# A change to a kernel

A Trainium2 kernel in raw Bass. Each change is traced through the code before it is run; then its result is given, and at the end why.

## The inputs

From the reference program:

~~~python
D_MODEL = 1024
BATCH = 1
SEQ = 256
DEPTH = 2
HEAD_DIM = 64
MOBA_HEADS = D_MODEL // (2 * HEAD_DIM)
MOBA_BLOCK = 256
MOBA_TOPK = 3
NSA_HEADS = D_MODEL // (2 * HEAD_DIM)
NSA_KV_GROUPS = 2
NSA_HEADS_PER_GROUP = NSA_HEADS // NSA_KV_GROUPS
NSA_CMP_BLOCK = 32
NSA_CMP_STRIDE = 16
NSA_CMP_HIDDEN = 256
NSA_SLC_BLOCK = 64
NSA_TOPN = 16
NSA_WINDOW = 512
NSA_FORCE_SCORE = 1e6
FOX_HEADS = D_MODEL // HEAD_DIM
D_FF = 4 * D_MODEL
REL_BUCKETS = 32
REL_MAX_DISTANCE = 1024
QUERY_BLOCK = 128
SEQ_ALIGN = MOBA_BLOCK
RMS_EPS = 1e-5
NEG_INF = -1e30
MOBA_W = MOBA_HEADS * HEAD_DIM
NSA_W = NSA_HEADS * HEAD_DIM
NSA_KV_W = NSA_KV_GROUPS * HEAD_DIM
EVEN_SPLITS = (MOBA_W, MOBA_W, MOBA_W, NSA_W) + (NSA_KV_W,) * 6 + (3 * NSA_HEADS,)
EVEN_IN = sum(EVEN_SPLITS)
FOX_W = FOX_HEADS * HEAD_DIM
ODD_SPLITS = (FOX_W, FOX_W, FOX_W, FOX_HEADS)
ODD_IN = sum(ODD_SPLITS)
N_BIAS_HEADS = MOBA_HEADS + NSA_HEADS
DEPTH_2 = 1
D_MIX = D_MODEL
D_POOL = D_MIX // 2
Q_BLOCK = 128
def setup_inputs(seed=0):
    out = dict(first_inputs(seed))
    for name, value in second_inputs(seed + 1).items():
        if name != "x":
            out[name + "_2"] = value
    return out
def setup_inputs(seed=0):
    import zlib
    import numpy as np
    out = dict(_drawn_inputs(seed))
    spreads = {}
    factors = {'mix_norm': 5.207,
     'cmp_pos_k': 8.0,
     'final_norm': 2.842,
     'b_ada_2': 2.908,
     'g_ffn1_2': 7.293,
     'g_mix_2': 4.866,
     'pool_scale_2': 6.509,
     'g_ffn2_2': 7.564}
    for name, (base, spread) in spreads.items():
        noise = np.random.default_rng([zlib.crc32(name.encode()), seed]).standard_normal(out[name].shape)
        drawn = base * np.exp(spread * noise) if base else spread * noise
        out[name] = jnp.asarray(drawn.astype(out[name].dtype))
    for name, factor in factors.items():
        out[name] = (out[name] * factor).astype(out[name].dtype)
    return out
~~~

## The kernel

This version passes the check below. Parts that the changes do not touch are left out, as marked.

~~~python
from contextlib import ExitStack
from functools import partial
import numpy as np
import concourse.bass as bass
from concourse import mybir
F32 = mybir.dt.float32
F32R = mybir.dt.float32r
ALU = mybir.AluOpType
ACT = mybir.ActivationFunctionType
AX_X = mybir.AxisListType.X
P = 128
T = 256
TT = T // P
D = 1024
KT = D // P
HD = 64
# ... lines 17 to 19 left out
RING = 4
FF1 = 4096 // T
FF2 = 2816 // T
# ... lines 23 to 35 left out
FIRST = {}
# ... lines 37 to 49 left out
BANK_A = (0, 1, 3, 6)
BANK_B = (4, 7, 2, 5)
BANK_S, BANK_PT = 6, 3
# ... lines 53 to 55 left out
class Tick:
    def __init__(self, tag, j, u, part, parts):
        self.tag, self.j, self.u, self.part, self.parts = tag, j, u, part, parts
        self.s, self.t, self.pv, self.closed = [], [], [], []
        done = part + 1 if parts <= 2 or (tag.startswith("out") and j == 2) else part // 2 + 1
        self.halves = 2 * (self.u + 2) + (2 if parts == 1 else done)
# ... lines 62 to 93 left out
MLP_ORDER = [("A", 0), ("A", 1)] + [f for j in range(FF1 - 2) for f in (("F", j + 2), ("R", j))] + [("R", FF1 - 2), ("R", FF1 - 1)]
GLU_ORDER = ([("A", 0), ("A", 1)] + [f for j in range(FF2 - 1) for f in (("G", j + 1), ("U", j + 1), ("D", j))] + [("D", FF2 - 1)])
def spread(first, where):
    return {first + n: w for n, w in enumerate(where)}
# ... lines 98 to 130 left out
def build(nc, stream, ada, cols, x, c_row, rel_table, rel_pick, dil_bias, pool_mat, b_forget, final_norm, g_final, out):
    ctx = ExitStack()
    with ctx:
        base = [-(-nc.sbuf_base // 64) * 64]
        def place(name, shape, dt=F32, at=None):
            size = -(-int(np.prod(shape[1:])) * 4 // 64) * 64
            if at is None:
                at = base[0]
                base[0] += size
            return nc.alloc_sbuf_tensor_at(name, list(shape), dt, offset=at)
        def sem(name):
            return ctx.enter_context(nc.semaphore(name))
        raw_at = base[0]
# ... lines 144 to 151 stand in the diff
        k_at = base[0]
        k_two = place("k_two", [P, 8, 2, T], F32R)
        kl_at = base[0]
        k_lo2 = place("k_lo2", [P, 8, 2, T], F32R)
        TILE = 2 * T * 4
        hid_hi = place("hid_hi", [P, 3, 2 * T], F32R, at=q_at)
        hid_lo = place("hid_lo", [P, 3, 2 * T], F32R, at=q_at + 3 * TILE)
# ... lines 159 to 162 left out
        pcT = [place(f"pcT{c}", [16, 2, T], at=at_) for c, at_ in enumerate(
# ... lines 164 to 184 left out
        hid_act = place("hid_act", [P, 3, 2 * T], at=soft_at)
        hid_f = place("hid_f", [P, 2 * T], at=soft_at + 3 * TILE)
        shifted = place("shifted", [P, 4, 2, P], at=soft_at + 4 * TILE)
        rpick = place("rpick", [33, REL], at=soft_at)
        rrow = place("rrow", [16, REL], at=soft_at + 2048)
        fz = place("fz", [16, 4, T], at=soft_at)
# ... lines 191 to 196 stand in the diff
        kc = place("kc", [P, 2, 2, 16], F32R)
        vcmp = place("vcmp", [16, 2, HD])
        hidc = place("hidc", [P, 2, 2, 32])
        hidc_e = place("hidc_e", [P, 2, 2, 32])
        pc = place("pc", [P, 16, 16])
        low = place("low", [P, CMP_COL + 16])
# ... lines 203 to 228 left out
        ps = [ctx.enter_context(nc.psum_tensor(f"bank{i}", [P, 512], F32)) for i in range(8)]
# ... lines 230 to 236 left out
        raw_landed = [sem(f"raw_landed{i}") for i in range(RING)]
# ... lines 238 to 244 left out
        unit_used = sem("unit_used")
# ... lines 246 to 302 left out
        act_feat = sem("act_feat")
# ... lines 304 to 308 left out
        hid_ready = sem("hid_ready")
        fz_done = sem("fz_done")
        wf_ready = sem("wf_ready")
        fz_taken = sem("fz_taken")
        fz_exp = sem("fz_exp")
        cum_ready = sem("cum_ready")
        cum_stored = sem("cum_stored")
        c_landed = sem("c_landed")
        silu_ready = sem("silu_ready")
# ... lines 318 to 323 stand in the diff
        row_landed = sem("row_landed")
        u_taken = sem("u_taken")
        pooled_done = sem("pooled_done")
        pooled_taken = sem("pooled_taken")
        y_done = sem("y_done")
        y_hi = sem("y_hi")
# ... lines 330 to 347 left out
        TILES = {"even": [(4, 0, 0), (5, 0, T), (6, 1, 0), (7, 1, T)] + [(m, m % 2, 0) for m in range(4)],
# ... lines 349 to 366 left out
        STACKS = {("kskw", 0): (5, True, 4), ("nq0", 0): (4, False, 4), ("nq1", 0): (5, False, 6),
# ... lines 368 to 372 left out
        STACK_NO = {key: n_ for n_, key in enumerate(STACKS)}
        NORMS = ["mix0", "mlp0", "mix1", "mlp1", "gf1", "gmix", "gf2", "last"]
        NORM = {n: 2 * i for i, n in enumerate(NORMS)}
        TURN = {n: 8 * i for i, n in enumerate(NORMS)}
        TURN_BANKS = {n: (BANK_B if "mix" in n else BANK_A,) * 2 for n in NORMS}
        TURN_BANKS["gf1"] = (BANK_B, BANK_A)
        EPS = {n: (1e-5 if n in ("mix0", "mlp0", "mix1", "mlp1") else 1e-6) for n in NORM}
        EPS_FINAL = 1e-5
        SHIFTS = {"gf1": 0, "gmix": 4, "gf2": 8}
        SUMS = {n: 3 * i for i, n in enumerate(["out_even", "mlp0", "out_fox", "mlp1", "glu0", "out_dil", "glu1"])}
# ... lines 383 to 393 stand in the diff
                return range(0)
            (first, last), j0, n = ADA_OF[name], *{"mlp0": (2, FF1 - 2), "mlp1": (2, FF1 - 4), "glu0": (1, FF2 - 3)}[name]
            return range(first + (last - first) * min(j - j0, n) // n, first + (last - first) * min(j - j0 + 1, n) // n)
        block = ctx.enter_context(nc.Block())
        @block.sync
        def _(sp):
            sp.dma_start(h[:, 0, :], x[0:P, :]).then_inc(x_landed[0], 16)
            for part in range(2):
                part_ = slice(HALF * part, HALF * part + HALF)
                sp.dma_start(raw[:, 0, part_], stream[0][:, part_]).then_inc(first_landed[part], 16)
            sp.dma_start(h[:, 1, :], x[P:T, :]).then_inc(x_landed[1], 16)
            for u in range(1, N_UNITS):
                if u >= RING:
                    sp.wait_ge(unit_used, u - RING + 1)
# ... lines 408 to 411 left out
                sp.dma_start(raw[:, u % RING, :], stream[u]).then_inc(raw_landed[u % RING], 16)
                if u in (RING - 1, RING + 1):
                    half = (u - RING + 1) // 2
                    sp.dma_start(cmpw[:, half, :], stream[N_UNITS + half]).then_inc(cmp_landed[half], 16)
            for t in range(TT):
                for k in range(2):
                    half = slice(512 * k, 512 * k + 512)
# ... lines 419 to 421 left out
        def wait_raw(engine, u, part):
            if u == 0:
                engine.wait_ge(first_landed[part], 16)
            else:
                engine.wait_ge(raw_landed[u % RING], 16 * (u // RING + (u % RING != 0)))
        @block.gpsimd
        def _(pool):
            def zeros(tiles, before):
                pool.memset(k_lo2[HD:P, tiles, 0, :].bitcast(F32), 0.0).then_inc(zeros_ready, 1)
                pool.wait_ge(zeros_ready, before + 1)
                pool.memset(k_lo2[0:HD, tiles, 1, :].bitcast(F32), 0.0).then_inc(zeros_ready, 1)
                pool.wait_ge(zeros_ready, before + 2)
            def scale(first, last):
                for i in range(first, last):
                    pool.wait_ge(weight_ready, i + 1)
                    for t, lo, hi in ((1, 0, 256), (0, 256, 384)):
                        p_ = prob[:, i % 4, lo:hi]
                        ins = pool.tensor_scalar(p_, p_, wgt[:, 2 * i + t:2 * i + t + 1], 1.0, ALU.mult, ALU.mult)
# ... lines 440 to 456 left out
            pool.wait_ge(unit_used, 3)
            pool.dma_start(rel_band[:, HEADS:16, :], bass.AP(rel_dram, HEADS * (REL + 1), [[1, P], [REL + 1, HEADS], [1, T]])).then_inc(rel_landed[0], 16)
            pool.wait_ge(unit_used, FIRST["kskw"])
            pool.dma_start(rel_band[:, 0:HEADS, :], bass.AP(rel_dram, 0, [[1, P], [REL + 1, HEADS], [1, T]])).then_inc(rel_landed[1], 16)
            scale(*EVEN)
            pool.wait_ge(bank_turned, TURN["mlp0"] + 8)
# ... lines 463 to 465 left out
            pool.wait_ge(ada_done, ADA_OF["mlp0"][1])
# ... lines 467 to 470 left out
            for c in range(4):
                if c > 0:
                    pool.wait_ge(unit_used, FIRST["qk_fox"] + c - 1)
                pool.dma_start(cum_row[:, 4 * c:4 * c + 4, :], bass.AP(cum_dram, 4 * c * T, [[0, P], [T, 4], [1, T]])).then_inc(cum_landed[c], 16)
            scale(*FOX)
            pool.wait_ge(bank_turned, TURN["mlp1"] + 8)
# ... lines 477 to 479 left out
            pool.tensor_tensor(gate_row[:, :], row[:, :], row[:, :], ALU.mult).then_inc(gain_squared, 1)
# ... lines 481 to 489 left out
        def _(act):
            steps = [0]
            def chain(ins):
                steps[0] += 1
                ins.then_inc(act_step, 1)
                act.wait_ge(act_step, steps[0])
            halves = [0]
            def round_half():
                if halves[0] < 2 * N_UNITS:
# ... lines 499 to 501 left out
                    nc.scalar.activation(w_hi[:, u % RING, part_], raw[:, u % RING, part_], ACT.Copy).then_inc(hi_ready, 1)
                    halves[0] += 1
            def advance(upto):
                while halves[0] < 2 * min(upto, N_UNITS):
# ... lines 506 to 510 left out
                    nc.scalar.activation(w_hi[:, u % RING, :], raw[:, u % RING, :], ACT.Copy).then_inc(hi_ready, 2)
# ... lines 512 to 515 left out
            def sums_of_squares(name, t):
# ... lines 517 to 519 left out
                for k in range(2):
# ... lines 521 to 526 left out
                    nc.scalar.activation(tok[:, t, half], h[:, t, half], ACT.Square, scale=1.0 / 32, accum_out=accum).then_inc(sumsq, 1)
            def root(name, t):
                act.wait_ge(mean_ready, 2 * NORMS.index(name) + t + 1)
# ... lines 530 to 533 left out
            def turned(name, t, gain, shift=None):
                m = TURN[name] + 4 * t
                ts = slice(t * P, (t + 1) * P)
                for c in range(4):
# ... lines 538 to 543 left out
                    for k in range(2):
                        kt = 2 * c + k
                        src = ps[TURN_BANKS[name][t][c]][:, k * P:(k + 1) * P]
# ... lines 547 to 556 left out
            def scale(name):
                act.wait_ge(inv_ready, NORM[name] + 1)
                inv = fin[:, 0, 12:13] if name == "gf1" else stat[:, 7, 0:1]
                for k in range(2):
                    half = slice(512 * k, 512 * k + 512)
                    nc.scalar.activation(tok[:, 0, half], h[:, 0, half], ACT.Copy, scale=inv).then_inc(rows_scaled_act, 1)
# ... lines 563 to 571 left out
            def stack(key):
                bank, keys, tile = STACKS[key]
                act.wait_ge(unit_used, FIRST[key[0]] + key[1] + 1)
# ... lines 575 to 579 left out
                for b in range(2):
                    src = ps[bank][HD * b:HD * b + HD, :].rearrange("p (a b) -> p a b", a=2)
# ... lines 582 to 585 left out
            def pairs(v):
                act.wait_ge(unit_used, FIRST["kcvc"] + 1)
                for g in range(2):
                    src = ps[4][HD * g:HD * g + HD, v * T:(v + 1) * T]
# ... lines 590 to 592 left out
            def values(kind, which):
                act.wait_ge(unit_used, FIRST[V_PHASE[kind]] + 4)
                for t, bank, w, c0 in [value_moves(kind)[k] for k in which]:
                    nc.scalar.activation(v_cols(kind, t, c0, w), ps[bank][:, 0:w], ACT.Copy).then_inc(values_act, 1)
            def take_gate(j, banks):
                for n in range(2):
                    act.wait_ge(gate_done, 2 * j + n + 1)
                    nc.scalar.activation(gate_row[:, 512 * n:512 * n + 512], ps[banks[n]][:, :],
                                         ACT.Copy, scale=(1.0 if j == 1 else 0.5)).then_inc(gate_taken, 1)
            def mixer(kind, ticks, extras):
                prev = None
                for tick in ticks:
# ... lines 605 to 608 left out
                    if halves[0] < tick.halves:
                        round_half()
                    for j in tick.t:
                        if j % 2 == 0:
# ... lines 613 to 615 left out
                            nc.scalar.activation(probT[:, j % 4, :], ps[BANK_PT][:, 0:SW], ACT.Copy).then_inc(probsT_act, 1)
# ... lines 617 to 626 left out
                    if prev is not None:
                        for n in prev.closed:
                            m, bank, c0 = TILES[kind][n]
# ... lines 630 to 633 left out
                            nc.scalar.activation(q_two[:, m, 0, :], ps[bank][:, c0:c0 + T], ACT.Copy).then_inc(tile_hi, 1)
                    prev = tick
            def begin(name, gates=None):
                u0 = FIRST[name]
                gated = gates is not None
                width = T if gated else 2 * T
                for t in range(TT):
                    if t == 0:
                        act.wait_ge(rows_done, BEGIN[name] + 1)
                    else:
                        act.wait_ge(unit_used, u0 + 2)
                    nc.scalar.activation(hid_act[:, 1 + t, 0:width], ps[BEGIN_BANKS[t]][:, 0:width],
                                         ACT.Silu if gated else ACT.Relu).then_inc(row_act, 1)
                    if t == 0:
                        for half in range(4):
                            round_half()
                if gated:
                    take_gate(gates, (3, 6))
# ... lines 652 to 657 stand in the diff
                silu_of_c(1 if name == "mlp0" else 2)
                for n, (kind, j) in enumerate(MLP_ORDER[:-1]):
# ... lines 660 to 667 stand in the diff
                for n, (kind, j) in enumerate(GLU_ORDER[:-1]):
# ... lines 669 to 676 stand in the diff
            act.dma_start(par[:, 0:COLS["pool_scale"]], cols[:, 0:COLS["pool_scale"]]).then_inc(norms_landed, 16)
            act.dma_start(par[:, COLS["pool_scale"]:N_COLS], cols[:, COLS["pool_scale"]:N_COLS]).then_inc(par_landed, 16)
            act.wait_ge(dve_step, 1)
            squares("mix0", 0)
            round_half()
            round_half()
# ... lines 683 to 688 left out
            nc.scalar.activation(rrow[:, :], ps[6][0:16, 0:REL], ACT.Copy).then_inc(rel_rows_sb, 1)
# ... lines 690 to 692 left out
            def even_extras(tick):
                if tick.at("kcvc", 0, 0):
                    act.wait_ge(unit_used, FIRST["v_even"] + 4)
# ... lines 696 to 701 left out
                for v, where in enumerate((("nq1", 0, 2), ("qm0", 0, 3))):
                    if tick.at(*where):
                        act.wait_ge(cmp_used, 2 * v + 2)
                        nc.scalar.activation(hid_e[:, v, :], ps[(2, 7)[v]][HD:HD + 30, 0:256], ACT.Copy).then_inc(hidden_half, 1)
                for v, where in enumerate((("qm0", 0, 0), ("km0", 0, 2))):
# ... lines 707 to 710 left out
                if tick.at("qm0", 0, 2):
                    act.wait_ge(ck_done, 1)
                    nc.scalar.activation(kc[:, :, 0, 0:15], ps[2][:, 0:32].rearrange("p (g n) -> p g n", g=2)[:, :, 0:15],
                                         ACT.Copy).then_inc(kc_hi, 1)
# ... lines 715 to 717 left out
                if tick.at("km1", 0, 3):
                    act.wait_ge(cv_done, 1)
                    nc.scalar.activation(vcmp[0:15, :, :], ps[7][0:15, 256:384], ACT.Copy).then_inc(vcmp_ready, 1)
                for c, where in enumerate(CT_AT):
                    if tick.at(*where):
                        act.wait_ge(cprobsT, c + 1)
                        nc.scalar.activation(pcT[c][0:15, :, :], ps[(2, 2, 2, 7)[c]][0:15, :].rearrange("p (a b) -> p a b", a=2),
                                             ACT.Copy).then_inc(cprobsT_sb, 1)
            mixer("even", EVEN_TICKS, even_extras)
            norm_turn("mlp0", pc_("mlp0", KT))
            mlp("mlp0")
# ... lines 729 to 748 left out
            def dil_extras(tick):
# ... lines 750 to 752 left out
                if tick.at("qk_dil", 0, 0):
                    act.wait_ge(unit_used, FIRST["uv_dil"] + 4)
                    for t in range(TT):
                        nc.scalar.activation(u_rows[:, t, :], ps[BANK_A[2 * t]][:, :], ACT.Copy).then_inc(u_taken, 1)
                if tick.at("qk_dil", 0, 1):
                    for c in range(2):
                        act.wait_ge(pooled_done, c + 1)
                        nc.scalar.activation(pooledT[:, 2 * c:2 * c + 2, :], ps[(7, 2)[c]][:, :].rearrange("p (g t) -> p g t", g=2),
                                             ACT.Copy).then_inc(pooled_taken, 1)
# ... lines 762 to 773 left out
            for t in range(TT):
# ... lines 775 to 777 left out
                nc.scalar.activation(tok[:, t, 0:512], ada_raw[:, t, 0:512], ACT.Copy, scale=stat[:, 7, t:t + 1]).then_inc(out_ready_act, 1)
        @block.vector
        def _(dve):
            steps = [0]
            def chain(ins):
                steps[0] += 1
                ins.then_inc(dve_step, 1)
                dve.wait_ge(dve_step, steps[0])
            halves = [0]
            def rest_half():
                if halves[0] < 2 * N_UNITS:
                    u, part = halves[0] // 2, halves[0] % 2
                    dve.wait_ge(hi_ready, halves[0] + 1)
                    part_ = slice(HALF * part, HALF * part + HALF)
                    nc.vector.tensor_tensor(w_lo[:, u % RING, part_], raw[:, u % RING, part_], w_hi[:, u % RING, part_].bitcast(F32),
                                            ALU.subtract).then_inc(lo_ready, 1)
                    halves[0] += 1
            def advance(upto):
                while halves[0] < 2 * min(upto, N_UNITS):
# ... lines 797 to 801 left out
                    nc.vector.tensor_tensor(w_lo[:, u % RING, :], raw[:, u % RING, :], w_hi[:, u % RING, :].bitcast(F32),
                                            ALU.subtract).then_inc(lo_ready, 2)
                    halves[0] += 2
            def add(name, sums, gate, t, k):
                if (t, k) == (1, 1):
                    dve.wait_ge(unit_used, FIRST[sums] + dict(PHASES)[sums])
                else:
                    dve.wait_ge(sums_done, SUMS[sums] + 2 * t + k + 1)
                half = slice(512 * k, 512 * k + 512)
                to = h[:, t, half]
                bank = (BANK_B if sums.startswith("out") else BANK_A)[2 * t + k]
                if gate is None:
                    nc.vector.tensor_tensor(to, ps[bank][:, :], to, ALU.add).then_inc(h_ready, 1)
                else:
                    chain(nc.vector.tensor_tensor(tok[:, t, half], ps[bank][:, :], gate[:, half], ALU.mult))
                    nc.vector.tensor_tensor(to, to, tok[:, t, half], ALU.add).then_inc(h_ready, 1)
            def inverse_root(name, t):
                n = NORM[name]
                dve.wait_ge(sumsq, squares_before(name, t) + 2)
                nc.vector.tensor_scalar(stat[:, 2, t:t + 1], stat[:, 0, t:t + 1], stat[:, 1, t:t + 1], EPS[name],
                                        ALU.add, ALU.add).then_inc(mean_ready, 1)
# ... lines 823 to 827 left out
                nc.vector.tensor_tensor(stat[:, 7, t:t + 1], y, b, ALU.mult).then_inc(inv_ready, 1)
            def scale(name, t):
                dve.wait_ge(inv_ready, NORM[name] + t + 1)
                inv = fin[:, t, 12:13] if name == "gf1" else stat[:, 7, t:t + 1]
                for k in range(2):
                    half = slice(512 * k, 512 * k + 512)
                    nc.vector.tensor_scalar(tok[:, t, half], h[:, t, half], inv, None, ALU.mult).then_inc(rows_scaled, 1)
# ... lines 835 to 839 left out
            def two_inverse_roots(t):
# ... lines 841 to 844 left out
                nc.vector.scalar_tensor_tensor(out=f[:, 4:5], in0=f[:, 5:6], scalar=EPS["gf1"], in1=f[:, 6:7],
                                               op0=ALU.mult, op1=ALU.add).then_inc(mean_ready, 1)
# ... lines 847 to 852 left out
                nc.vector.tensor_tensor(f[:, 12:14], y, b, ALU.mult).then_inc(inv_ready, 1)
# ... lines 854 to 902 left out
            def stack(key):
                bank, keys, tile = STACKS[key]
                for b in range(2):
                    dve.wait_ge(feat_hi, 2 * STACK_NO[key] + b + 1)
                    rows_ = slice(HD * b, HD * b + HD)
                    src = ps[bank][rows_, :].rearrange("p (a b) -> p a b", a=2)
                    hi = (k_two if keys else q_two)[rows_, tile:tile + 2, b, :]
                    dst = k_lo2[rows_, tile:tile + 2, b, :] if keys else q_two[HD * (1 - b):HD * (1 - b) + HD, tile:tile + 2, b, :]
                    ins = nc.vector.scalar_tensor_tensor(out=dst, in0=src, scalar=1.0 if keys else -0.125, in1=hi.bitcast(F32),
                                                         op0=ALU.mult, op1=ALU.subtract)
                    ins.then_inc(feat_taken, 1)
            def values(kind, which):
                dve.wait_ge(unit_used, FIRST[V_PHASE[kind]] + 4)
                for t, bank, w, c0 in [value_moves(kind)[k] for k in which]:
                    nc.vector.tensor_copy(v_cols(kind, t, c0, w), ps[bank][:, 0:w]).then_inc(values_dve, 1)
            def mixer(kind, ticks, extras):
                prev = None
                for tick in ticks:
                    for i in tick.s:
# ... lines 922 to 925 left out
                        for t, lo, hi in ((1, 0, 256), (0, 256, 384)):
                            kk = 2 * i + t
                            ins = nc.vector.tensor_tensor_reduce(
                                logit[:, i % 2, lo:hi], ps[BANK_S][:, lo:hi], bias(t),
                                1.0, 4 * BIG, ALU.add, ALU.min, low[:, kk:kk + 1])
# ... lines 931 to 939 left out
                    if halves[0] < tick.halves:
                        rest_half()
                    for i in tick.s:
# ... lines 943 to 946 left out
                        else:
                            chain(nc.vector.tensor_tensor(w, inv_gates[:, :, gate], d, ALU.mult))
                            nc.vector.reciprocal(w, w).then_inc(weight_ready, 1)
                    extras(tick)
                    if prev is not None:
                        for n in prev.closed:
                            m, bank, c0 = TILES[kind][n]
                            dve.wait_ge(tile_hi, TILES_BEFORE[kind] + (n | 1 if kind == "even" and n < 4 else n) + 1)
# ... lines 955 to 960 stand in the diff
                dve.wait_ge(hid_ready, x * 3 + 2)
                nc.vector.tensor_tensor(hid_lo[:, slot, :], hid_f[:, :], hid_hi[:, slot, :].bitcast(F32),
                                        ALU.subtract).then_inc(hid_ready, 1)
            def last_norm(t):
                for k in range(2):
                    half = slice(512 * k, 512 * k + 512)
                    nc.vector.scalar_tensor_tensor(out=h[:, t, half], in0=h[:, t, half], scalar=fin[:, t, 13:14], in1=row[:, half],
                                                   op0=ALU.mult, op1=ALU.mult).then_inc(h_final, 1)
            def gains(names):
                for name in names:
                    j = ("gf1", "gmix", "gf2").index(name)
                    g = gainc[:, KT * j:KT * j + KT]
                    cols_ = slice(3 * j * KT, 3 * j * KT + 3 * KT)
                    dve.wait_ge(ada_done, 3 * j * KT + 3 * KT)
                    chain(nc.vector.tensor_tensor(modc[:, cols_], modc[:, cols_], pc_("b_ada", 3 * KT, 3 * j * KT), ALU.add))
                    chain(nc.vector.tensor_scalar(g, modc[:, 3 * j * KT + KT:3 * j * KT + 2 * KT], 1.0, None, ALU.add))
                    if name == "gf1":
                        chain(nc.vector.tensor_tensor(g, g, pc_("final", KT), ALU.mult))
                    nc.vector.tensor_tensor(g, g, pc_(name, KT), ALU.mult).then_inc(gain_ready, 1)
            def modulation_column(p):
                dve.wait_ge(ada_landed[p % ADA_BUFS], 16 * (p // ADA_BUFS + 1))
                part = ada_raw[:, p % ADA_BUFS, :]
                nc.vector.tensor_tensor_reduce(part, part, silu_row[:, :], 1.0, 0.0, ALU.mult, ALU.add,
                                               modc[:, p:p + 1]).then_inc(ada_done, 1)
            def begin(name, gated=False):
                for t in range(TT):
                    dve.wait_ge(row_act, 2 * BEGIN[name] + t + 1)
                    rows_ = hid_act[:, 1 + t, 0:(T if gated else 2 * T)]
                    nc.vector.tensor_tensor(rows_, rows_, ps[BEGIN_BANKS[t]][:, T:2 * T] if gated else rows_, ALU.mult).then_inc(hid_rows, 1)
# ... lines 990 to 992 left out
                for n, bank in enumerate(HIDDEN_BANKS[name]):
                    dve.wait_ge(act_feat, act_feat_before[name] + n + 1)
                    nc.vector.tensor_tensor(hid_lo[:, n, :], ps[bank][:, :], hid_hi[:, n, :].bitcast(F32), ALU.subtract).then_inc(hid_ready, 3)
            def mlp(name):
                u0, x0 = FIRST[name], act_feat_before[name]
                begin(name)
                for n, (kind, j) in enumerate(MLP_ORDER[:-1]):
                    if n >= 2:
# ... lines 1001 to 1017 stand in the diff
                u0, x0 = FIRST[name], act_feat_before[name]
                begin(name, True)
# ... lines 1020 to 1034 stand in the diff
                        if (name, j) == ("glu0", FF2 - 2):
                            gains(("gf2",))
                        if name == "glu0" and j in (2, 4):
                            last_norm(j // 2 - 1)
            nc.vector.memset(kc[:, :, :, 15:16].bitcast(F32), 0.0)
            chain(nc.vector.memset(stat[:, 9, :], 1.0))
# ... lines 1041 to 1055 left out
            def even_extras(tick):
                if tick.at("qm1", 0, 0):
                    dve.wait_ge(rel_landed[1], 16)
                if tick.at("kcvc", 0, 0):
                    values("even", (0,))
                    dve.wait_ge(gates_exp, 1)
                    chain(nc.vector.tensor_scalar(inv_gates[:, :, :], gates_e[:, :, :], 1.0, None, ALU.add))
                if tick.at("kcvc", 0, 1):
                    values("even", (2,))
                if tick.at("nq0", 0, 1):
# ... lines 1066 to 1068 left out
                    chain(nc.vector.tensor_copy(pc[:, 8:16, 0:15], rel_late(31, 15)))
                if tick.at("kskw", 0, 1) or tick.at("nq0", 0, 0):
# ... lines 1071 to 1073 left out
                    for g in range(2):
                        src = bass.AP(pair, v * 512 + g * T, [list(pair[:, v, g, 0:1].ap[0]), [2, 16], [16, 15]])
                        dst = blk[:, v, :, 15 * g:15 * g + 15]
                        ins = nc.vector.tensor_tensor(dst, src, pos.unsqueeze(2).to_broadcast([P, 16, 15]), ALU.add)
                    ins.then_inc(blocks_ready, 1)
                for v, where in enumerate((("nq1", 0, 2), ("qm0", 0, 3))):
                    if tick.at(*where):
                        dve.wait_ge(hidden_half, v + 1)
                        nc.vector.tensor_tensor(hid30[:, v, :], ps[(2, 7)[v]][0:30, 0:256], hid_e[:, v, :], ALU.add).then_inc(hidden_rows, 1)
                for v, where in enumerate((("qm0", 0, 0), ("km0", 0, 2))):
                    if tick.at(*where):
                        dve.wait_ge(hidden_exp, v + 1)
                        e = hidc_e[:, v, :, 0:30]
                        chain(nc.vector.tensor_scalar(e, e, 1.0, None, ALU.add))
                        chain(nc.vector.reciprocal(e, e))
                        nc.vector.tensor_tensor(hidc[:, v, :, 0:30], ps[(2, 7)[v]][:, 0:64].rearrange("p (h n) -> p h n", h=2)[:, :, 0:30],
                                                e, ALU.mult).then_inc(hidc_ready, 1)
                if tick.at("qm0", 0, 2):
                    dve.wait_ge(kc_hi, 1)
                    nc.vector.tensor_tensor(kc[:, :, 1, 0:15], ps[2][:, 0:32].rearrange("p (g n) -> p g n", g=2)[:, :, 0:15],
                                            kc[:, :, 0, 0:15].bitcast(F32), ALU.subtract).then_inc(kc_ready, 1)
                if tick.at("km0", 0, 2):
# ... lines 1096 to 1101 left out
                    nc.vector.tensor_tensor(pc[:, :, 0:15], pc[:, :, 0:15], lo_.unsqueeze(2).to_broadcast([P, 16, 15]),
                                            ALU.subtract).then_inc(cshifted, 1)
                if tick.at("km0", 0, 3):
# ... lines 1105 to 1113 left out
                    nc.vector.tensor_tensor(pc[:, :, 0:15], pc[:, :, 0:15], w_.unsqueeze(2).to_broadcast([P, 16, 15]),
                                            ALU.mult).then_inc(cscaled, 1)
# ... lines 1116 to 1120 left out
            nc.vector.tensor_tensor(wf_lo[:, :, :], wf, wf_hi[:, :, :].bitcast(F32), ALU.subtract).then_inc(wf_ready, 1)
            advance(FIRST["v_fox"] + 4)
            def fox_extras(tick):
                if tick.at("v_fox", 2, 1):
# ... lines 1125 to 1133 left out
                    nc.vector.tensor_tensor_scan(cum[:, :], fz[:, 1, :], fz[:, 0, :], 0.0, ALU.mult, ALU.add).then_inc(cum_ready, 1)
# ... lines 1135 to 1152 left out
            def dil_extras(tick):
                if tick.at("qk_dil", 0, 1):
                    values("dil", (0, 1))
                if tick.at("qk_dil", 1, 1):
                    for c in range(2):
                        dve.wait_ge(y_hi, c + 1)
                        for k in range(2):
                            m = 2 * c + k
                            ins = nc.vector.scalar_tensor_tensor(
                                out=q_two[:, 4 + m, 1, :], in0=ps[(7, 2)[c]][:, k * T:(k + 1) * T], scalar=pc_("pool_scale", 1, m),
                                in1=q_two[:, 4 + m, 0, :].bitcast(F32), op0=ALU.mult, op1=ALU.subtract)
# ... lines 1164 to 1169 left out
            glu("glu1")
            dve.wait_ge(row_landed, 32)
            dve.wait_ge(gate_taken, 6)
            def gain_out(t):
                dve.wait_ge(h_ready, 4 * (NORMS.index("last") - 1) + 2 * t + 1)
                nc.vector.tensor_tensor(ada_raw[:, t, 0:512], h[:, t, 0:512], row[:, 0:512], ALU.mult).then_inc(gained, 1)
            def scale_out(t):
                half = slice(512, D)
                nc.vector.scalar_tensor_tensor(out=tok[:, t, half], in0=h[:, t, half], scalar=stat[:, 7, t:t + 1], in1=row[:, half],
                                               op0=ALU.mult, op1=ALU.mult).then_inc(out_ready, 1)
            for t in range(TT):
                add("last", "glu1", gate_row, t, 0)
                add("last", "glu1", gate_row, t, 1)
# ... lines 1183 to 1187 left out
        def _(pe):
# ... lines 1189 to 1192 left out
            def wait_weights(u, part):
                pe.wait_ge(lo_ready, 2 * u + part + 1)
            def feature_part(u, bank, part, parts):
                wh = w_hi[:, u % RING, :].rearrange("p (k c) -> p k c", k=KT)
                wl = w_lo[:, u % RING, :].rearrange("p (k c) -> p k c", k=KT)
                n = KT // max(parts, 2)
                for first in range(KT * part // parts, KT * (part + 1) // parts, n):
                    if first % 4 == 0:
                        wait_weights(u, first // 4)
                    for nt in range(2):
                        for k in range(first, first + n):
                            cols_ = slice(nt * P, nt * P + P)
                            ins = three(ps[bank][:, nt * T:(nt + 1) * T], wh[:, k, cols_], wl[:, k, cols_],
# ... lines 1206 to 1211 stand in the diff
                ts = slice(t * P, (t + 1) * P)
                wait_weights(u + j, half)
                pe.wait_ge(act_split, TURN[name] + 4 * t + 2 * j + half + 1)
                for k in (2 * half, 2 * half + 1):
                    ins = three(ps[BEGIN_BANKS[t]][:, :], a_hi[:, 4 * j + k, ts], a_lo[:, 4 * j + k, ts], wh[:, k, :], wl[:, k, :],
                                j == 0 and k == 0, j == 1 and k == 3)
                if half == 1 and t == 1:
                    ins.then_inc(unit_used, 1)
                elif (half, j) == (1, 1):
                    ins.then_inc(rows_done, 1)
            def turn_hidden(name, t):
                pe.wait_ge(hid_rows, 2 * BEGIN[name] + t + 1)
                for n, bank in enumerate(HIDDEN_BANKS[name]):
                    for nt in range(2):
                        f = 2 * n + nt
                        ins = nc.tensor.transpose(ps[bank][:, nt * T + t * P:nt * T + t * P + P], hid_act[:, 1 + t, f * P:(f + 1) * P], ident)
                ins.then_inc(hid_turned, 1)
            def row_part(u, banks, l_hi, l_lo, width, start, stop, part, parts, by_rows=False, sums=False, opening=False):
                wh = w_hi[:, u % RING, 0:2 * width].rearrange("p (k c) -> p k c", k=2)
                wl = w_lo[:, u % RING, 0:2 * width].rearrange("p (k c) -> p k c", k=2)
# ... lines 1232 to 1234 left out
                elif by_rows:
# ... lines 1236 to 1240 left out
                for k, t, n in order[8 * part // parts:8 * (part + 1) // parts]:
# ... lines 1242 to 1244 left out
                    sl = slice(512 * n, 512 * n + w)
                    ins = three(ps[banks[2 * t + n]][:, 0:w], l_hi(k)[:, t * P:(t + 1) * P], l_lo(k)[:, t * P:(t + 1) * P],
                                wh[:, k, sl], wl[:, k, sl], start and k == 0, stop and k == 1)
                    if sums and k == 1 and (t, n) != (1, 1):
                        ins.then_inc(sums_done, 1)
                if part == parts - 1:
                    ins.then_inc(unit_used, 1)
            def turn_rows(name, t):
                n = NORMS.index(name)
                for c in range(4):
                    if c % 2 == 0 and t == 0 and n > 0:
                        pe.wait_ge(rows_scaled_act, 2 * (n - 1) + c // 2 + 1)
                    elif c % 2 == 0:
# ... lines 1258 to 1311 left out
            def scores(kind, i, first):
# ... lines 1313 to 1323 left out
                bank = ps[BANK_S]
# ... lines 1325 to 1418 left out
            def even_extras(tick):
# ... lines 1420 to 1452 left out
                for c, where in enumerate(CT_AT):
                    if tick.at(*where):
# ... lines 1455 to 1457 left out
                        elif c > 0:
# ... lines 1459 to 1467 left out
            def even_unit(tick):
# ... lines 1469 to 1471 left out
                elif tag == "kcvc":
                    feature_part(u, 4, part, 2)
                elif tag == "out_even":
# ... lines 1475 to 1480 left out
            def mlp(name, then):
                u0, x0 = FIRST[name], act_feat_before[name]
                def rows_(j, part, parts, by_rows=False):
                    if part == 0:
                        pe.wait_ge(hid_ready, (x0 + j) * 3 + 3)
                    row_part(u0 + MLP_ORDER.index(("R", j)), BANK_A, lambda k: hid_hi[:, j % 3, k * T:(k + 1) * T],
                             lambda k: hid_lo[:, j % 3, k * T:(k + 1) * T], D, j == 0, j == FF1 - 1, part, parts, by_rows, sums=j == FF1 - 1)
                begin_hidden(name, name)
# ... lines 1489 to 1499 stand in the diff
            def glu(name, then, gates):
                u0, x0 = FIRST[name], act_feat_before[name]
                def rows_(j, part, parts, by_rows=False):
                    if part == 0:
                        pe.wait_ge(hid_ready, (x0 + j) * 3 + 3)
                    row_part(u0 + GLU_ORDER.index(("D", j)), BANK_A, lambda k: hid_hi[:, j % 3, k * T:(k + 1) * T],
                             lambda k: hid_lo[:, j % 3, k * T:(k + 1) * T], D, j == 0, j == FF2 - 1, part, parts, by_rows, sums=j == FF2 - 1)
                begin_hidden("gf1" if name == "glu0" else "gf2", name)
                gate_rows(gates, (3, 6))
# ... lines 1509 to 1519 stand in the diff
                        rows_(j, 0, 1)
                end_stage(then, lambda n, part: rows_(FF2 - 2 + n, part, 4, True))
            def end_mixer(kind, then):
                out_part(kind, 3, 0)
                out_part(kind, 3, 1)
                end_rows(then, lambda n, part: out_part(kind, 2 + n, part))
            end_mixer("even", "mlp0")
            mlp("mlp0", "mix1")
            begin_values("mix1", lambda j, part: value_part("mix1", "v_fox", j, part, 4))
            def fox_extras(tick):
                if tick.at("v_fox", 2, 0):
                    pe.wait_ge(wf_ready, 1)
                    pe.wait_ge(act_split, TURN["mix1"] + 8)
                    for k in range(KT):
                        ins = three(ps[7][0:16, 0:T], wf_hi[:, k, :], wf_lo[:, k, :], a_hi[:, k, :], a_lo[:, k, :], k == 0, k == KT - 1)
                    ins.then_inc(fz_done, 1)
            def fox_unit(tick):
                if tick.tag == "v_fox":
                    value_part("mix1", "v_fox", tick.j, tick.part, 2)
                elif tick.tag == "qk_fox":
# ... lines 1540 to 1543 left out
            end_mixer("fox", "mlp1")
            mlp("mlp1", "gf1")
            pe.wait_ge(gain_ready, 2)
            glu("glu0", "gmix", 0)
# ... lines 1548 to 1610 left out
def lay_out(a):
# ... lines 1612 to 1639 left out
    parts += in_order(GLU_ORDER, A=firsts(np.concatenate([a["w1_gate_2"][0][:, 0:T], a["w1_up_2"][0][:, 0:T]], axis=1)),
                      G=feats(a["w1_gate_2"][0]), U=feats(a["w1_up_2"][0]), D=rows(a["w1_down_2"][0]))
# ... lines 1642 to 1644 left out
    parts += in_order(GLU_ORDER, A=firsts(np.concatenate([a["w2_gate_2"][0][:, 0:T], a["w2_up_2"][0][:, 0:T]], axis=1)),
                      G=feats(a["w2_gate_2"][0]), U=feats(a["w2_up_2"][0]), D=rows(a["w2_down_2"][0]))
# ... lines 1647 to 1653 left out
        np.eye(P, dtype=np.float32), col(a["mix_norm"][0]), col(a["mlp_norm"][0]), col(a["mix_norm"][1]), col(a["mlp_norm"][1]),
# ... lines 1655 to 1674 left out
~~~

## The check

Each version is built for the chip and then run in the instruction-level simulator with its race detector on. The run must end, and the outputs must be finite and agree with the reference within bounds. A version can fail by a data race, a semaphore race, a deadlock, NaN or inf, wrong values, a read of memory that it has not written, or a refusal by the build. The simulator fills memory that was never written with NaN and refuses most reads of bytes that still belong to an earlier tile. The race detector takes semaphore waits and drains, with what follows from them, as order. Queue order serves between TensorE's matmuls and transposes, except in the row-tile case below; on another engine it does not order a compute instruction's write after an earlier compute instruction's read, whatever the distance. It also counts as data races, when nothing orders them, two engines on one PSUM bank and 32-partition quadrant, reads included; two matmuls from different row tiles of one tiling mode into one bank and quadrant; and two Pool instructions in which different Q7 cores both read or both write the same 16 partitions, the cores being counted from each operand's start partition. A wait on an engine's compute instruction covers its earlier compute instructions. Most reads of SBUF or PSUM bytes last written under another tensor's name are refused, padding included.

## Change 1, to the kernel above

~~~diff
--- before.py
+++ after.py
@@ -144,8 +144,8 @@
         raw = place("raw", [P, RING, UNIT])
         w_lo = place("w_lo", [P, RING, UNIT], F32R, at=raw_at)
         w_hi = place("w_hi", [P, RING, UNIT], F32R)
-        a_hi = place("a_hi", [P, KT, T], F32R)
-        a_lo = place("a_lo", [P, KT, T], F32R)
+        a_two = place("a_two", [P, 2, KT, T], F32R)
+        a_hi, a_lo = a_two[:, 0, :, :], a_two[:, 1, :, :]
         h = place("h", [P, TT, D])
         q_at = base[0]
         q_two = place("q_two", [P, 8, 2, T], F32R)
@@ -191,6 +191,7 @@
         cum = place("cum", [16, T], at=soft_at + 4 * T * 4)
         wf_hi = place("wf_hi", [P, KT, 16], F32R, at=soft_at + 5 * T * 4)
         wf_lo = place("wf_lo", [P, KT, 16], F32R, at=soft_at + 5 * T * 4 + KT * 64)
+        cross = place("cross", [P, 2, 2, T])
         par = place("par", [P, N_COLS])
         ident_r = place("ident_r", [P, P], F32R)
         tri_r = place("tri_r", [P, P], F32R)
@@ -318,6 +319,10 @@
         ada_landed = [sem(f"ada_landed{i}") for i in range(ADA_BUFS)]
         ada_done = sem("ada_done")
         gain_ready = sem("gain_ready")
+        crossed = sem("crossed")
+        up_crossed = sem("up_crossed")
+        gate_summed = sem("gate_summed")
+        up_summed = sem("up_summed")
         gate_done = sem("gate_done")
         gate_taken = sem("gate_taken")
         dil_landed = sem("dil_landed")
@@ -383,11 +388,13 @@
         def squares_before(name, t):
             return 4 * NORMS.index(name) + 2 * t
         act_feat_before = {"mlp0": 0, "mlp1": FF1, "glu0": 2 * FF1, "glu1": 2 * FF1 + FF2}
+        GLU_BEFORE = {"glu0": 0, "glu1": 2 * (FF2 - 1)}
+        CROSS_BEFORE = {"mlp0": -4, "mlp1": 2 * FF1 - 8, "glu0": 4 * FF1 - 10, "glu1": 4 * FF1 + 2 * FF2 - 12}
         BEGIN = {"mlp0": 0, "mlp1": 1, "glu0": 2, "glu1": 3}
         BEGIN_BANKS = (4, 7)
         HIDDEN_BANKS = {"mlp0": (2, 5), "mlp1": (2, 5), "glu0": (0,), "glu1": (0,)}
-        MLP_BANKS = (7, 5, 4)
-        GLU_BANKS = ((4, 7), (2, 5))
+        MLP_BANKS = ((4, 7), (2, 5))
+        GATE_BANKS, UP_BANKS = (2, 5), (4, 7)
         ADA_OF = {"mlp0": (0, 30), "mlp1": (30, 48), "glu0": (48, N_ADA)}
         def ada_pieces(name, j):
             if name not in ADA_OF:
@@ -652,6 +659,9 @@
                 for n, bank in enumerate(HIDDEN_BANKS[name]):
                     act.wait_ge(hid_turned, 2 * BEGIN[name] + 2)
                     nc.scalar.activation(hid_hi[:, n, :], ps[bank][:, :], ACT.Copy).then_inc(act_feat, 1)
+            def rests(slot, banks, done):
+                for nt, bank in enumerate(banks):
+                    nc.scalar.activation(cross[:, slot, nt, :], ps[bank][:, T:2 * T], ACT.Copy).then_inc(done, 1)
             def mlp(name):
                 u0 = FIRST[name]
                 begin(name)
@@ -660,8 +670,18 @@
                     if n >= 2:
                         advance(u0 + n + 3)
                     if kind == "F":
+                        x = act_feat_before[name] + j
+                        if j > 2:
+                            act.wait_ge(hid_ready, (x - 1) * 3 + 2)
                         act.wait_ge(unit_used, u0 + n + 1)
-                        nc.scalar.activation(hid_act[:, j % 3, :], ps[MLP_BANKS[j % 3]][:, :], ACT.Relu).then_inc(act_feat, 1)
+                        rests(0, MLP_BANKS[j % 2], crossed)
+                    if kind == "R" and j + 2 < FF1:
+                        j += 2
+                        x = act_feat_before[name] + j
+                        act.wait_ge(hid_ready, x * 3 + 2)
+                        chain(nc.scalar.activation(hid_act[:, j % 3, :], hid_act[:, j % 3, :], ACT.Relu))
+                        chain(nc.scalar.activation(hid_f[:, :], hid_act[:, j % 3, :], ACT.Square))
+                        nc.scalar.activation(hid_hi[:, j % 3, :], hid_f[:, :], ACT.Copy).then_inc(act_feat, 1)
             def glu(name, gates):
                 u0 = FIRST[name]
                 begin(name, gates)
@@ -669,8 +689,17 @@
                     if n >= 2:
                         advance(u0 + n + 3)
                     if kind == "G":
+                        if j > 1:
+                            act.wait_ge(gate_summed, GLU_BEFORE[name] + 2 * (j - 1))
                         act.wait_ge(unit_used, u0 + n + 1)
-                        nc.scalar.activation(hid_act[:, j % 3, :], ps[GLU_BANKS[j % 2][0]][:, :], ACT.Silu).then_inc(act_feat, 1)
+                        rests(0, GATE_BANKS, crossed)
+                    if kind == "U":
+                        if j > 1:
+                            act.wait_ge(up_summed, GLU_BEFORE[name] + 2 * (j - 1))
+                        act.wait_ge(unit_used, u0 + n + 1)
+                        rests(1, UP_BANKS, up_crossed)
+                        act.wait_ge(gate_summed, GLU_BEFORE[name] + 2 * j)
+                        nc.scalar.activation(hid_act[:, j % 3, :], hid_act[:, j % 3, :], ACT.Silu).then_inc(act_feat, 1)
             def silu_of_c(n):
                 act.wait_ge(c_landed, 16 * n)
                 nc.scalar.activation(silu_row[:, :], silu_row[:, :], ACT.Silu).then_inc(silu_ready, 1)
@@ -955,6 +984,10 @@
                             nc.vector.tensor_tensor(q_two[:, m, 1, :], ps[bank][:, c0:c0 + T], q_two[:, m, 0, :].bitcast(F32),
                                                     ALU.subtract).then_inc(tile_split, 1)
                     prev = tick
+            def sums(to, slot, banks, taken, before, done):
+                for nt, bank in enumerate(banks):
+                    dve.wait_ge(taken, before + nt + 1)
+                    nc.vector.tensor_tensor(to[:, nt * T:(nt + 1) * T], ps[bank][:, 0:T], cross[:, slot, nt, :], ALU.add).then_inc(done, 1)
             def hidden_part(x, slot):
                 dve.wait_ge(hid_ready, x * 3 + 1)
                 nc.vector.tensor_copy(hid_hi[:, slot, :], hid_f[:, :]).then_inc(hid_ready, 1)
@@ -1001,17 +1034,18 @@
                         advance(u0 + n + 3)
                     if kind == "F":
                         x = x0 + j
-                        dve.wait_ge(act_feat, x + 1)
-                        dve.wait_ge(hid_ready, x * 3)
+                        dve.wait_ge(unit_used, u0 + n + 1)
                         if j >= 3:
+                            dve.wait_ge(act_feat, x - 2)
                             dve.wait_ge(unit_used, u0 + MLP_ORDER.index(("R", j - 3)) + 1)
-                        src = hid_act[:, j % 3, :]
-                        nc.vector.tensor_tensor(hid_f[:, :], src, src, ALU.mult).then_inc(hid_ready, 1)
-                        hidden_part(x, j % 3)
+                        sums(hid_act[:, j % 3, :], 0, MLP_BANKS[j % 2], crossed, CROSS_BEFORE[name] + 2 * j, hid_ready)
                         if j == 2:
                             dve.wait_ge(silu_ready, 1 if name == "mlp0" else 2)
                         for p in ada_pieces(name, j):
                             modulation_column(p)
+                        dve.wait_ge(act_feat, x + 1)
+                        nc.vector.tensor_tensor(hid_lo[:, j % 3, :], hid_f[:, :], hid_hi[:, j % 3, :].bitcast(F32),
+                                                ALU.subtract).then_inc(hid_ready, 1)
                         if (name, j) == ("mlp1", FF1 - 2):
                             gains(("gf1", "gmix"))
             def glu(name):
@@ -1020,15 +1054,19 @@
                 for n, (kind, j) in enumerate(GLU_ORDER[:-1]):
                     if n >= 2:
                         advance(u0 + n + 3)
+                    if kind == "G":
+                        dve.wait_ge(unit_used, u0 + n + 1)
+                        sums(hid_act[:, j % 3, :], 0, GATE_BANKS, crossed, CROSS_BEFORE[name] + 2 * j, gate_summed)
                     if kind == "U":
                         x = x0 + j
                         dve.wait_ge(unit_used, u0 + n + 1)
+                        dve.wait_ge(hid_ready, x * 3)
+                        sums(hid_f[:, :], 1, UP_BANKS, up_crossed, GLU_BEFORE[name] + 2 * (j - 1), up_summed)
+                        dve.wait_ge(up_summed, GLU_BEFORE[name] + 2 * j)
                         dve.wait_ge(act_feat, x + 1)
-                        dve.wait_ge(hid_ready, x * 3)
                         if j >= 3:
                             dve.wait_ge(unit_used, u0 + GLU_ORDER.index(("D", j - 3)) + 1)
-                        nc.vector.tensor_tensor(hid_f[:, :], hid_act[:, j % 3, :], ps[GLU_BANKS[j % 2][1]][:, :],
-                                                ALU.mult).then_inc(hid_ready, 1)
+                        nc.vector.tensor_tensor(hid_f[:, :], hid_act[:, j % 3, :], hid_f[:, :], ALU.mult).then_inc(hid_ready, 1)
                         hidden_part(x, j % 3)
                         for p in ada_pieces(name, j):
                             modulation_column(p)
@@ -1206,6 +1244,21 @@
                                         a_hi[:, k, :], a_lo[:, k, :], k == 0 and nt == 0, k == KT - 1 and nt == 1)
                 if part == parts - 1:
                     ins.then_inc(unit_used, 1)
+            def wide_part(u, bank, nt, halves):
+                wh = w_hi[:, u % RING, :].rearrange("p (k c) -> p k c", k=KT)
+                wl = w_lo[:, u % RING, :].rearrange("p (k c) -> p k c", k=KT)
+                cols_ = slice(nt * P, nt * P + P)
+                for half in halves:
+                    wait_weights(u, half)
+                    for k in range(4 * half, 4 * half + 4):
+                        nc.tensor.matmul(ps[bank][:, 0:2 * T], wh[:, k, cols_], a_two[:, :, k, :], start=k == 0, stop=False)
+                        ins = nc.tensor.matmul(ps[bank][:, T:2 * T], wl[:, k, cols_], a_hi[:, k, :], start=False, stop=k == KT - 1)
+                if (nt, half) == (1, 1):
+                    ins.then_inc(unit_used, 1)
+            def wide_unit(u, banks):
+                for half in range(2):
+                    for nt in range(2):
+                        wide_part(u, banks[nt], nt, (half,))
             def first_rows(name, u, j, t, half):
                 wh = w_hi[:, (u + j) % RING, :].rearrange("p (k c) -> p k c", k=4)
                 wl = w_lo[:, (u + j) % RING, :].rearrange("p (k c) -> p k c", k=4)
@@ -1489,11 +1542,12 @@
                 turn_hidden(name, 0)
                 for n, (kind, j) in enumerate(MLP_ORDER):
                     if (kind, j) == ("F", 2):
-                        feature_part(u0 + n, MLP_BANKS[2], 0, 2)
+                        wide_part(u0 + n, MLP_BANKS[0][0], 0, (0, 1))
                         turn_hidden(name, 1)
-                        feature_part(u0 + n, MLP_BANKS[2], 1, 2)
+                        wide_part(u0 + n, MLP_BANKS[0][1], 1, (0, 1))
                     elif kind == "F":
-                        feature_part(u0 + n, MLP_BANKS[j % 3], 0, 1)
+                        pe.wait_ge(hid_ready, (x0 + j - 2) * 3 + (3 if j == 3 else 2))
+                        wide_unit(u0 + n, MLP_BANKS[j % 2])
                     if kind == "R" and j < FF1 - 2:
                         rows_(j, 0, 1)
                 end_stage(then, lambda n, part: rows_(FF1 - 2 + n, part, 4, True))
@@ -1509,11 +1563,16 @@
                 turn_hidden(name, 0)
                 for n, (kind, j) in enumerate(GLU_ORDER):
                     if (kind, j) == ("G", 1):
-                        feature_part(u0 + n, GLU_BANKS[1][0], 0, 2)
+                        wide_part(u0 + n, GATE_BANKS[0], 0, (0, 1))
                         turn_hidden(name, 1)
-                        feature_part(u0 + n, GLU_BANKS[1][0], 1, 2)
-                    elif kind in "GU":
-                        feature_part(u0 + n, GLU_BANKS[j % 2]["GU".index(kind)], 0, 1)
+                        wide_part(u0 + n, GATE_BANKS[1], 1, (0, 1))
+                    elif kind == "G":
+                        pe.wait_ge(gate_summed, GLU_BEFORE[name] + 2 * (j - 1))
+                        wide_unit(u0 + n, GATE_BANKS)
+                    elif kind == "U":
+                        if j > 1:
+                            pe.wait_ge(up_summed, GLU_BEFORE[name] + 2 * (j - 1))
+                        wide_unit(u0 + n, UP_BANKS)
                     if kind == "D" and j < FF2 - 2:
                         if j == 0:
                             pe.wait_ge(gate_taken, 2 * gates + 2)
~~~

### Trace

1. Hunks in order.
- `a_two` replaces the `a_hi` and `a_lo` tensors, which become views of it.
- `cross` [P,2,2,T] is a new SBUF tensor of 4096 bytes per partition.
- Four semaphores are added: `crossed`, `up_crossed`, `gate_summed`, `up_summed`.
- The bases `GLU_BEFORE` and `CROSS_BEFORE` are added. The bank tables become `MLP_BANKS` ((4,7),(2,5)), `GATE_BANKS` (2,5), `UP_BANKS` (4,7).
- ACT gains `rests`. Its mlp loop copies the rests at F, then runs relu, square and the hi copy at R for j+2.
- The ACT glu loop copies rests at G and U, then applies Silu in place.
- DVE gains `sums`. Its mlp loop writes `hid_act` and then `hid_lo`; its glu loop sums the gate at G and the up half at U.
- PE gains `wide_part` and `wide_unit`, used by both loops with new waits.

2. Layout and arithmetic. `a_two` has 2·8·256·4 = 16384 bytes, the same as the two old tensors, with `a_hi` first. The wide matmul moves `a_two[:, :, k, :]`, two runs of 256, so 512 columns into one 2 KiB bank. Partitions come from dim 0, and F32R into fp32 PSUM is already used at 512 columns in `first_rows`. Columns 0:T get wh·hi. Columns T:2T get wh·lo, and the second matmul adds wl·hi. Adding the halves gives the three-product sum.

3. Do the accumulate bits survive? Each nt has its own bank. `start=k==0` is on the 512-column matmul, which sets every column's bit. The narrow matmul has start=False, so it adds. In `wide_unit` half 1 begins at k=4 without start. Stop falls only on the T:2T matmul at k=7, and the Trainium skill's PSUM page says the last flag changes nothing. The old feature product also left its nt=0 columns without a stop. The arithmetic holds.

4. Unit counting. `(nt, half) == (1, 1)` fires once: in the second `wide_part` of a split unit, or the fourth call of `wide_unit`. PE matmuls complete in program order, so the nt=0 bank is also complete at that count.

5. Bases. In mlp0, j=2 gives -4+4 = 0, so the waits are 1 and 2; j=15 ends at 28. mlp1 starts at 24+4 = 28 and ends at 56. glu0 starts at 54+2 = 56; ten G units make 76. glu1 starts at 64+22-12+2 = 76. `GLU_BEFORE` for glu1 is 20, which is ten pairs. All match.

6. `hid_ready` in mlp0. Begin adds 3 twice, giving 6. F2 (x=2) raises it to 7 and 8 by sums and to 9 by `hid_lo`. F3 gives 10, 11, 12, and x=15 ends at 48. `rows_` wants (x0+j)·3+3, so R2 waits for 9, which is right. All these increments are on DVE, and each x contributes three as before.

7. PSUM at MLP start. F2 writes bank 4 before `turn_hidden(name, 1)`. Is `BEGIN_BANKS[0]` still being read by ACT? `turn_hidden(name, 0)` waited for `hid_rows`, and DVE increments that after `row_act` for t=0. Bank 7 is written only after `turn_hidden(name, 1)`, which waits for t=1. Banks 2 and 5 hold the transposes; F3 waits for (x0+1)·3+3 = 6, the second hidden `hid_lo`, so both readers are finished.

8. PSUM in the steady state. F4 reuses (4,7) and waits for (x0+2)·3+2 = 8: DVE's sums for x=2 are finished, and each followed ACT's `crossed`. F15 reuses (2,5) behind x=13's second sum. Do ACT and DVE meet in one bank? DVE waits for `before + nt + 1` before reading bank nt, while ACT may be in the other bank. No conflict.

9. `cross` slot 0 in the MLP. At F3 ACT waits for (3-1)·3+2 = 8, so DVE has read both halves of x=2. F2 of mlp1 has no wait of its own, but ACT waited for hid_ready 47 at R13 of mlp0. G1 of glu0 is covered by the same kind of wait in mlp1.

10. `hid_act` in the MLP. F2's sums overwrite slot 2, where begin put t=1. DVE waits for `unit_used` of F2, whose last matmul follows the second transpose. F3's slot 0 held nothing from begin, and F4's slot 1 is likewise past its transpose. For F5, DVE waits `act_feat` x-2 = 3, meaning ACT's x=2 chain ended. ACT's Relu waits for x·3+2 and is chained before Square, which is chained before Copy. Both ACT read-after-writes are fenced.

11. `hid_f` and `hid_hi`. Could Square for x overwrite `hid_f` while DVE still reads it for x-1? The x·3+2 count includes that subtract's increment. ACT's own earlier Copy is ordered through `act_feat`, DVE, then `hid_ready`. For j=5, DVE waited for `("R", 2)` before its sums, so ACT's write of `hid_hi` slot 2 inherits PE's finish. The `hid_lo` write sits behind that same wait.

12. Does the MLP block itself? At F j, DVE waits for `act_feat` x+1, which ACT gives at the following R. ACT first calls `advance(u0+n+3)`, whose newest slot needs only a unit older than F j under a ring of 4. PE's F j+1 needs sums x-1, already made, and weights advanced at F j. ACT at R needs DVE's sums, which precede DVE's wait. The chain moves. At the end, R13 produces j=15, and R14 has j+2 = 16 and does nothing.

13. GLU start, G1. Banks 2 and 5 held the gf1 turn for t=0; `first_rows` waits through all eight `act_split` counts before G1. The exact incrementing line is left out, but the same count already protected bank 2 and the `a_hi` reads. U1 uses 4 and 7: the DVE products read T:2T there, and `hid_rows` for t=0 and t=1 was waited on in the two `turn_hidden` calls. Bank 0 is the hidden bank; D0 waits for its `hid_ready`.

14. GLU steady state. G2 waits `gate_summed` 2, U2 waits `up_summed` 2, and G10 waits 18. Both cross slots have ACT waits at the same counts. `hid_f` is written by the up sums only after `hid_ready` x·3, which for j=1 is begin's 3·(x0+1). The product then waits for `up_summed` 2j and `act_feat`. Silu waits for `gate_summed` 2j.

15. `hid_act` reuse in GLU: G4 writes slot 1, last read by DVE's product at U1. DVE queue order alone would not order that write. `hidden_part` waits for x·3+1 after the product, so the read is fenced. G1's slot 1 was transposed before G1 and is covered by `unit_used`.

16. GLU progress. DVE at G waits for ACT's G copy. ACT at U waits for gate sums already ahead on DVE, and DVE's `advance` at U needs ACT's `advance`, which stands before ACT's waits. PE's U2 needs the U1 sums, which do not depend on D. No cycle appears.

17. Stage handover. After glu0, ACT's last U waited `gate_summed` 20. The last slot-1 read is followed by DVE work that ACT waits on before glu1. Next turns need rows scaled after DVE's adds, so banks 2, 4, 5 and 7 are released.

18. Space and build. Only 4 KiB is added, and the full SBUF total cannot be formed from the printed lines. Four semaphores are added. Hidden uses of `a_hi` as a tensor rather than as a view are not visible; all printed uses index it.

19. Forecast: pass. The riskiest new access is ACT's Square into `hid_f` against DVE's previous subtract, closed by `act.wait_ge(hid_ready, x * 3 + 2)`. The remaining doubt is a build objection to space or to the two-run operand.

Verdict before the run: it passes the check (chance of passing: 85 in 100).

### Result

The version passed the check.

## Why change 1 passed

A near version deadlocked:

~~~text
DeadlockException: Deadlock detected!
simulate(): machine quiescent with 57 timeline(s) still parked — deadlock:
  core 0 I-1389: parked on SemWait { wait: SyncWait { sync_type: semaphore, id: 189, ant_name: Some("hid_ready"), wait_mode: sem_ge_imm, wait_value: Some(50), wait_reg: None }, receive_overhead_ns: 8 }
  core 0 I-222: parked on SemWait { wait: SyncWait { sync_type: semaphore, id: 125, ant_name: Some("unit_used"), wait_mode: sem_ge_imm, wait_value: Some(48), wait_reg: None }, receive_overhead_ns: 0 }
[cut]
~~~

From that version to this one:

~~~diff
--- before.py
+++ after.py
@@ -676,5 +676,5 @@
                         act.wait_ge(unit_used, u0 + n + 1)
                         rests(0, MLP_BANKS[j % 2], crossed)
-                    if n >= 3 and kind == "R":
+                    if kind == "R" and j + 2 < FF1:
                         j += 2
                         x = act_feat_before[name] + j
~~~

It could most easily have broken at the tail of the MLP loop on ACT. Relu, square and the hi copy for feature j+2 now run at `("R", j)`, so they lag one stage.

`MLP_ORDER[:-1]` ends with `("R", 14)`, and FF1 is 16. The guard `if kind == "R" and j + 2 < FF1:` admits R0 to R13, hence features 2 to 15, and skips R14.

The near version had `n >= 3 and kind == "R"`, which admits R14 (n = 30). In mlp0 j becomes 16, x is 16, and `act.wait_ge(hid_ready, x * 3 + 2)` asks for 50, the value in the message.

In mlp0 DVE brings `hid_ready` only to 48: 6 from the two begin banks and 3 for each of the 14 features from 2 to 15. The next increments come in mlp1's begin, behind `dve.wait_ge(act_feat, ...)`. The parked ACT would have to supply that count, so nothing can raise 48 to 50.

The `unit_used` 48 waiter is likely a follower; the printed message does not name its engine.

The deciding rule comes from the code: a wait needs an increment that does not itself depend on what the waiter does after that wait. The message confirms it.

The trace in hindsight. The forecast was right. Step 12 decided it: "R13 produces j=15, and R14 has j+2 = 16 and does nothing". That is the exact trip where the near version parked. Step 6 supplies the matching total, `hid_ready` 48 after x=15, and step 5's bases recount correctly (28, 56, 76, 76).



Step 13 (the gf1 turn's `act_split` increments), step 17 (the release of banks at handover) and step 18 (the SBUF total) rested partly on left-out lines. The pass settles for this build the doubts of step 19 about space and the two-run operand; it says nothing of the chip.

To carry over. When a stage is delayed to a later loop entry and works on j+2, run the final entries by hand and compare the last wait value with the total its producer can post before it depends on what the waiter does after that wait.
